# Adaptive-norm block: retention and differential attention heads, squared-ReLU MLP, final norm

A Trainium2 kernel in raw Bass, and a series of changes to it. Each change is traced through the code, then its result is given.

The kernel runs one transformer block over 512 tokens: a modulated norm, eight retention heads, eight differential-attention heads, an output projection, a second modulated norm, an MLP with a squared ReLU, and a final norm. Weights stream as chunks of eight 128x128 blocks. Most are split into a rounded half `w_hi` by ScalarE and a remainder `w_lo` by VectorE, and the tensor engine sums the products of the halves in PSUM. Each head is software-pipelined: the vector engine finishes one head's group norm while it prepares the next head's scores, and GpSimd forms remainders and powers. Counting semaphores order the engines, most with one count per chunk, head or tile, so a wait names how many increments must have happened.

## The inputs

The reference program's inputs, by name, type and shape:

~~~text
x: float32 [1, 512, 2048]
c: float32 [1, 2048]
w_ada: float32 [1, 2048, 12288]
b_ada: float32 [1, 12288]
norm1_w: float32 [1, 2048]
norm2_w: float32 [1, 2048]
w_in: float32 [1, 2048, 7168]
ret_gn_w: float32 [1, 1024]
diff_lq1: float32 [1, 64]
diff_lk1: float32 [1, 64]
diff_lq2: float32 [1, 64]
diff_lk2: float32 [1, 64]
diff_subln_w: float32 [1, 1024]
w_out: float32 [1, 2048, 2048]
w_mlp1: float32 [1, 2048, 8192]
w_mlp2: float32 [1, 8192, 2048]
final_norm_w: float32 [2048]
~~~

## The kernel

This version passes the check below. Parts that the changes do not touch are left out, as marked.

~~~python
from contextlib import ExitStack
import numpy as np
import concourse.bass as bass
from concourse import mybir
F32 = mybir.dt.float32
F32R = mybir.dt.float32r
BF16 = mybir.dt.bfloat16
ALU = mybir.AluOpType
ACT = mybir.ActivationFunctionType
AX_X = mybir.AxisListType.X
P128 = 128
D = 2048
TOK = 512
KT = D // P128
TB = TOK // P128
HD = 128
NRET = 8
NDIF = 8
DQK = HD // 2
FF = 4 * D
HALF = D // 2
NORM_EPS = 1e-6
GN_EPS = 1e-5
LAM_INIT = 0.8 - 0.6
QK_SCALE = float(DQK) ** -0.5
SQUARE_TOP = 1.8446e19
MEAN_TOP = 2.658e36
FLOOR = -3.0e38
LN_SCALE = 2.0 ** -64
BLOCKS = 8
CHUNK = BLOCKS * P128
NRAW = 4
NW = 2
NADA = 4
NADA_1 = 6
MLP_GROUPS = FF // P128 // BLOCKS
EARLY = 4
FIRST = KT
C_DIF = FIRST + 6 * EARLY + 8 * (NRET - 1 - EARLY)
C_OUT = C_DIF + 6 * NDIF
C_MLP = C_OUT + 2 * KT
PER_GROUP = 4 * BLOCKS
N_CHUNKS = C_MLP + PER_GROUP * MLP_GROUPS
A_RET = 4 * KT
N_ADA = 12 * KT
def ada_phase(h):
    if not isinstance(h, int):
        return Count(A_RET + 2 * (C_LOOP - COLS_8 * (EARLY + 1)), (2 * COLS_8, h))
    return Count(A_RET + 2 * (COLS_6 * (h - 1) if h <= EARLY else C_LAST))
ADA_6 = (0, 1, 1, 2, 0, 1)
ADA_8 = (1,) * 8
ADA_LAST = (0, 1, 1, 2, 0, 0)
COLS_6, COLS_8, COLS_LAST = sum(ADA_6), sum(ADA_8), sum(ADA_LAST)
C_LOOP = EARLY * COLS_6
C_LAST = C_LOOP + (NRET - 1 - EARLY) * COLS_8
C_GATE2 = C_LAST + COLS_LAST
assert C_GATE2 == 3 * KT
K_GROUPS = ((0,),) + tuple((k, k + 1) for k in range(1, KT - 1, 2)) + ((KT - 1,),)
GROUP_OF = {k: g for g, ks in enumerate(K_GROUPS) for k in ks}
WHOLE = tuple(range(1, KT, 2))
SPLIT = tuple(k for k in range(KT) if k not in WHOLE)
Y_SPLITS = ((2, 3, 4), (5, 6, 7), (8, 9), (10, 11, 12), (13, 14), (), (15,))
STRIP = [0, 512, 896, 1152]
STRIPS = 1280
ROWS = [0, 128, 384, 768]
V_B1, V_B, V_N1, V_N2, V_FIN, V_HEAD = 0, 32, 96, 112, 128, 144
N_VEC = 160
class Count:
    def __init__(self, base, *terms):
        self.base, self.terms = base, terms
    def __add__(self, n):
        return Count(self.base + n, *self.terms)
    def value(self, per=1, add=0):
        total = self.base // per + add
        for factor, register in self.terms:
            assert factor % per == 0
            total = (factor // per) * register + total
        return total
    def place(self, ring):
        assert all(factor % ring == 0 for factor, _ in self.terms)
        return self.base % ring
    def above(self, n):
        return bool(self.terms) or self.base >= n
def ada_place(a):
    if not a.above(A_RET):
        return a.base % NADA_1, a.base // NADA_1 + 1
    return a.place(NADA), a.value(NADA, 1 + -(-A_RET // NADA_1) - A_RET // NADA)
def made(s):
    if s.above(FIRST):
        return s.value(1, 1 - len(WHOLE))
    return SPLIT.index(s.base) + 1
def w_place(s):
    return (s + (KT - len(WHOLE))).place(NW) if s.above(FIRST) else SPLIT.index(s.base) % NW
# ... lines 94 to 99 left out
def block_kernel(nc, x_t, c, ada, weights, vecs, lams, rot, decay, ident_in, mask_in, out):
    with ExitStack() as ctx:
        def sb(name, shape, dt=F32):
            return ctx.enter_context(nc.sbuf_tensor(name, shape, dt))
        def sem(name):
            return ctx.enter_context(nc.semaphore(name))
# ... lines 106 to 110 left out
        act_lo = act_lo_at.enter_context(nc.sbuf_tensor("act_lo", [P128, KT, TOK], F32R))
# ... lines 112 to 134 left out
        def in_turn(*groups):
            made = []
            for i, group in enumerate(groups):
                stack = ctx if i == len(groups) - 1 else ExitStack()
                made += [stack.enter_context(nc.sbuf_tensor(name, shape, dt)) for name, shape, dt in group]
# ... lines 140 to 153 left out
        def square_at(m):
            return hf[:, m % 2] if m < KT and m % 4 >= 2 else sq[:, m % 2]
        heads = ExitStack()
        def sbh(name, shape, dt=F32):
            return heads.enter_context(nc.sbuf_tensor(name, shape, dt))
# ... lines 159 to 170 left out
        def ada_at(r):
            if r < NADA:
                return ada_sb[:, r]
            return prob[:].rearrange("p a b -> p (a b)")[:, (r - NADA) * HALF:(r - NADA + 1) * HALF]
# ... lines 175 to 186 left out
        scores_seen = sbh("scores_seen", [P128, 1])
        heads.close()
        u_hi = sb("u_hi", [P128, BLOCKS, TOK], F32R)
        u_lo = sb("u_lo", [P128, BLOCKS, TOK], F32R)
        relu = sb("relu", [P128, 2, TOK])
        usq = sb("usq", [P128, 2, TOK])
        bank = [ctx.enter_context(nc.psum_tensor(f"bank{i}", [P128, TOK], F32)) for i in range(8)]
        ps_a, ps_b, ps_c, ps_d = bank[4:8]
        c_landed, vec_landed = sem("c_landed"), sem("vec_landed")
        lam_landed, ident_landed, mask_landed = sem("lam_landed"), sem("ident_landed"), sem("mask_landed")
        rot_landed, decay_landed = sem("rot_landed"), sem("decay_landed")
        raw_landed = [sem(f"raw_landed{i}") for i in range(NRAW)]
        ada_landed = [sem(f"ada_landed{i}") for i in range(NADA_1)]
# ... lines 200 to 202 left out
        silu_ready, dot_done = sem("silu_ready"), sem("dot_done")
        mod_summed, mod_ready, scale_ready = sem("mod_summed"), sem("mod_ready"), sem("scale_ready")
        modr_summed, modr_ready = sem("modr_summed"), sem("modr_ready")
        lam_dotted, lam_exped, lam_ready = sem("lam_dotted"), sem("lam_exped"), sem("lam_ready")
        sq_ready, ssq_ready = sem("sq_ready"), sem("ssq_ready")
        mean_done, tok_v_ready, tok_r_ready = sem("mean_done"), sem("tok_v_ready"), sem("tok_r_ready")
        spread_done, r_all_ready = sem("spread_done"), sem("r_all_ready")
        hf_ready, h_ready = sem("hf_ready"), sem("h_ready")
        act_hi_ready, act_ready = sem("act_hi_ready"), sem("act_ready")
        q_read, k_read, q_ready, k_ready = sem("q_read"), sem("k_read"), sem("q_ready"), sem("k_ready")
        v_ready, gate_ready, y_ret_ready = sem("v_ready"), sem("gate_ready"), sem("y_ret_ready")
        v_summed, v_mean_ready = sem("v_summed"), sem("v_mean_ready")
        scores_done, scores2_done, strips_ready = sem("scores_done"), sem("scores2_done"), sem("strips_ready")
# ... lines 216 to 235 left out
        def _(sp):
# ... lines 237 to 294 left out
            for tb in range(TB):
                if tb < 3:
                    sp.wait_ge(scaled_v, tb + 1)
                else:
                    sp.wait_ge(scaled_s, 1)
                sp.dma_start(out[tb * P128:(tb + 1) * P128, :], rows_out[:, tb]).then_inc(out_written, 16)
            sp.wait_ge(out_written, 16 * TB)
        @block.tensor
        def _(pe):
            def split_products(pairs, s):
# ... lines 305 to 313 left out
                for i, acc, hi, _, _, last, _ in pairs:
                    mm = pe.matmul(acc[:], w_lo[:, w, i * P128:(i + 1) * P128], hi, start=False, stop=last)
                mm.then_inc(chunk_done, 1)
            def tile_chunk(s, b, half):
                split_products([(i, bank[b], act_hi[:, 8 * half + i], act_lo[:, 8 * half + i],
                                 half == 0 and i == 0, half == 1 and i == BLOCKS - 1, None)
                                for i in range(BLOCKS)], s)
            def first_chunk(k):
                split_products([(i, bank[i], act_hi[:, k], act_lo[:, k], k == 0, k == KT - 1,
                                 (act_ready, SPLIT.index(k) + 1) if i == 0 else None) for i in range(BLOCKS)], Count(k))
            def whole_chunk(k):
                pe.wait_ge(raw_landed[k % NRAW], 16 * (k // NRAW + 1))
                pe.wait_ge(h_ready, WHOLE.index(k) + 1)
                for i in range(BLOCKS):
                    mm = pe.matmul(bank[i][:], raw[:, k % NRAW, i * P128:(i + 1) * P128], xy[:, k],
                                   start=k == 0, stop=k == KT - 1)
                mm.then_inc(chunk_done, 1)
            def quad_chunk(s, j, ready0):
                split_products([(i, bank[i % 4], act_hi[:, 2 * j + i // 4], act_lo[:, 2 * j + i // 4],
                                 j == 0 and i < 4, j == 7 and i >= 4,
                                 (act_ready, ready0 + 2 * j + i // 4 + 1) if i % 4 == 0 else None)
                                for i in range(BLOCKS)], s)
            def token_scale(n):
                pe.wait_ge(ssq_ready, [KT, 2 * KT, 3 * KT][n - 1])
                for tb in range(TB):
                    mm = pe.matmul(ps_a[:, tb:tb + 1], ssq[:, tb * P128:(tb + 1) * P128], inv_d[:], start=True, stop=True)
                mm.then_inc(mean_done, 1)
                if n < 3:
                    pe.wait_ge(tok_r_ready, n)
                    for tb in range(TB):
                        mm = pe.matmul(ps_b[:, tb * P128:(tb + 1) * P128], tok_r[:, tb:tb + 1].broadcast_to([P128, P128]),
                                       ident, start=True, stop=True)
                    mm.then_inc(spread_done, 1)
            def exact_product(acc, stationary, moving, start=True, stop=True):
                pe.matmul(acc, stationary[0], moving[0], start=start, stop=False)
                pe.matmul(acc, stationary[0], moving[1], start=False, stop=False)
                return pe.matmul(acc, stationary[1], moving[0], start=False, stop=stop)
            def exact_turn(acc, hi, lo):
                pe.matmul(acc, hi, ident_r[:], start=True, stop=False)
                return pe.matmul(acc, lo, ident_r[:], start=False, stop=True)
            def ret_scores(hp):
                pe.wait_ge(q_ready, hp + 1)
                pe.wait_ge(k_ready, hp + 1)
                for jb, (acc, at) in enumerate([(ps_a, 0), (ps_b, 0), (ps_c, 0), (ps_c, 256)]):
                    n = TOK - jb * P128
                    keys = slice(jb * P128, (jb + 1) * P128)
                    mm = exact_product(acc[:, at:at + n], (k_hi[:, keys], k_lo[:, keys]),
                                       (q_hi[:, jb * P128:], q_lo[:, jb * P128:]))
                mm.then_inc(scores_done, 1)
            def dif_scores(hp, blocks, done):
                for ib, banks, at in blocks:
                    n = (ib + 1) * P128
                    queries = slice(ib * P128, (ib + 1) * P128)
                    for i, (q, k) in enumerate(((q_hi, k_hi), (q_hi, k_lo), (q_lo, k_hi))):
                        for comp, acc in enumerate(banks):
                            rows = slice(comp * DQK, (comp + 1) * DQK)
                            mm = pe.matmul(acc[:, at:at + n], q[rows, queries], k[rows, 0:n], start=i == 0, stop=i == 2)
                mm.then_inc(done, 1)
            def dif_scores1(hp):
                pe.wait_ge(q_ready, hp + 1)
                pe.wait_ge(k_ready, hp + 1)
                pe.wait_ge(ve_ready, hp)
                dif_scores(hp, [(3, (ps_a, ps_b), 0), (2, (ps_c, ps_d), 0)], scores_done)
            def dif_scores2(hp):
                pe.wait_ge(wide_read, hp - NRET + 1)
                dif_scores(hp, [(1, (ps_a, ps_b), 0), (0, (ps_a, ps_b), 256)], scores2_done)
            def turn_v(hp):
                pe.wait_ge(v_ready, hp + 1)
                for tb in range(TB):
                    tokens = slice(tb * P128, (tb + 1) * P128)
                    mm = exact_turn(ps_d[:, tokens], v_hi[:, tokens], v_lo[:, tokens])
                mm.then_inc(v_turned, 1)
            def turn_diff(hp):
                pe.wait_ge(diff_ready, hp - NRET + 1)
# ... lines 388 to 400 left out
            def head_var(hp):
                pe.wait_ge(sq_lo_ready, hp + 1)
                pe.matmul(ps_c[:], inv_hd[:], sq_hi, start=True, stop=False)
                pe.matmul(ps_c[:], inv_hd[:], sq_lo, start=False, stop=True).then_inc(var_done, 1)
            def turn_dif_v(hp):
                pe.wait_ge(prob_ready, hp - NRET + 1)
                turn_v(hp)
# ... lines 408 to 453 left out
            def up_tile(g, t, q, s):
                pe.wait_ge(bank_free[t], 4 * g + 4)
                pe.wait_ge(relu_ready, 8 * g + 4 * q + t - 3)
                for half in range(2):
                    tile_chunk(s + half, t, half)
            def down_tile(g, t, q, s, first_wait):
                pe.wait_ge(bank_free[t], 4 * g + 4 + q)
                split_products([(i, bank[t], u_hi[:, i], u_lo[:, i], i == 0, i == BLOCKS - 1,
                                 (u_ready, 8 * g + i + 1) if first_wait else None) for i in range(BLOCKS)], s)
            def up_group(g, s0):
                with pe.Fori(0, 2) as q:
                    for t in range(4):
                        up_tile(g, t, q, Count(s0.base + 2 * t, *s0.terms, (8, q)))
            def down_group(g, s0):
                with pe.Fori(0, 4) as q:
                    for t in range(4):
                        down_tile(g, t, q, Count(s0.base + t, *s0.terms, (4, q)), t == 0)
# ... lines 471 to 483 left out
            def turn_tile(m):
# ... lines 485 to 487 left out
                for tb in range(TB):
                    mm = pe.transpose(bank[4 + m % 2][:, tb * P128:(tb + 1) * P128],
                                      hf[:, m % 2, tb * P128:(tb + 1) * P128], ident)
                mm.then_inc(z_turned, 1)
            for m in range(KT):
                down_tile(g, m % 4, m // 4, s0 + (16 + m), m == 0)
# ... lines 494 to 499 left out
        def _(act):
            def round_w(s):
                r, w = s.place(NRAW), w_place(s)
                act.wait_ge(raw_landed[r], 16 * s.value(NRAW, 1))
                before = w_before(s)
                if before is not None:
                    act.wait_ge(chunk_done, before)
                nc.scalar.activation(w_hi[:, w], raw[:, r], ACT.Copy).then_inc(hi_ready, 1)
            def spread(n):
                act.wait_ge(spread_done, n)
                nc.scalar.activation(r_all, ps_b[:], ACT.Copy).then_inc(r_all_ready, 1)
            def modulated_hi(n, k):
                act.wait_ge(hf_ready, KT * n + k + 1)
                shift = mod1[:, k, 1:2] if n == 0 else modr[:, 1, k:k + 1]
                if n == 0 and k in WHOLE:
                    nc.scalar.activation(xy[:, k], hf[:, k % 2], ACT.Identity, bias=shift).then_inc(h_ready, 1)
                nc.scalar.activation(act_hi[:, k], hf[:, k % 2], ACT.Identity, bias=shift).then_inc(act_hi_ready, 1)
            def square_x(m, x_wait):
                act.wait_ge(*x_wait)
                ring = 4 if m < KT else 2
                if m % KT >= ring:
                    act.wait_ge(ssq_ready, m - ring + 1)
                nc.scalar.activation(square_at(m), xy[:, m % KT], ACT.Square).then_inc(sq_ready, 1)
            def take_gate(h, source, s_end):
                act.wait_ge(chunk_done, s_end.value())
                to = xy[:, NRET + h] if isinstance(h, int) else xy[:, bass.ds(h + NRET, 1)].squeeze(1)
                nc.scalar.activation(to, source[:], ACT.Silu).then_inc(gate_ready, 1)
            def take_v(h, s_end):
                act.wait_ge(chunk_done, s_end.value())
                nc.scalar.activation(v_hi[:], bank[2][:], ACT.Copy).then_inc(v_hi_ready, 1)
            def round_rotated(n, to):
                act.wait_ge(rotated, n)
                nc.scalar.activation(to[:], rot_a, ACT.Copy).then_inc(rotated_hi, 1)
            def take_v_tok(hp):
                act.wait_ge(v_turned, hp + 1)
                nc.scalar.activation(v_tok[:].rearrange("p a b -> p (a b)"), ps_d[:], ACT.Copy).then_inc(v_tok_ready, 1)
            def centre_v(hp):
                act.wait_ge(v_turned, hp + 1)
# ... lines 538 to 542 left out
            def take_o(hp):
# ... lines 544 to 546 left out
                if not isinstance(hp, int) or hp >= 1:
                    act.wait_ge(y_part_ready, hp)
                nc.scalar.activation(o_sb, ps_a[:], ACT.Copy).then_inc(o_ready, 1)
            def square_o(hp):
                act.wait_ge(o_ready, hp + 1)
                nc.scalar.activation(sq_hi, o_sb, ACT.Square, scale=0.5)
                nc.scalar.activation(sq_head, o_sb, ACT.Square, scale=0.5).then_inc(sq_head_ready, 1)
# ... lines 554 to 559 left out
            def rough_root(hp):
# ... lines 561 to 563 left out
                act.wait_ge(ln_ready, hp + 1)
                nc.scalar.activation(rs0, rs0, ACT.Exp, scale=-0.5, bias=ln_shift[:, 0:1]).then_inc(rs0_ready, 1)
            def softmax(hp, blocks, ready, done):
                act.wait_ge(ready, hp - NRET + 1)
# ... lines 568 to 576 left out
            def softmax1(hp):
                softmax(hp, [(3, (ps_a, ps_b), 0), (2, (ps_c, ps_d), 0)], ntop_ready, prob_ready)
            def softmax2(hp):
                softmax(hp, [(1, (ps_a, ps_b), 0), (0, (ps_a, ps_b), 256)], ntop2_ready, prob2_ready)
                second_term(hp)
# ... lines 582 to 603 left out
                square_x(m, (x_landed[m // 2], 16))
            act.dma_start(rot_sb[:, 0], rot[0, 0]).then_inc(rot_landed, 16)
            act.dma_start(rot_sb[:, 1], rot[0, 1]).then_inc(rot_landed, 16)
            act.dma_start(decay_sb[:], decay[0]).then_inc(decay_landed, 16)
            if 0 in SPLIT:
                round_w(Count(0))
            spread(1)
            for g, ks in enumerate(K_GROUPS):
                for k in ks:
                    modulated_hi(0, k)
                for k in K_GROUPS[g + 1] if g + 1 < len(K_GROUPS) else ():
                    if k in SPLIT:
                        round_w(Count(k))
# ... lines 617 to 636 left out
            def split_y(k):
                if k < NRET:
                    act.wait_ge(y_ret_ready, k + 1)
                else:
                    act.wait_ge(y_dif_ready, k - NRET + 1)
                nc.scalar.activation(act_hi[:, k], xy[:, k], ACT.Copy).then_inc(act_hi_ready, 1)
            take_v(NRET + NDIF - 1, Count(C_OUT))
            split_y(0)
# ... lines 645 to 657 left out
            for g in range(1, 4):
                for t in range(4):
                    for half in range(2 if (g, t) != (1, 0) else 1):
                        round_w(Count(C_OUT + 8 * g + 2 * t + half + (1 if (g, t) != (1, 0) else 2)))
                    m = 4 * g + t
                    square_x(KT + m, (bank_free[m % 4], m // 4 + 1))
            spread(2)
            modulated_hi(1, 0)
            modulated_hi(1, 1)
            for j in range(8):
                if j < 7:
                    modulated_hi(1, 2 * j + 2)
                    modulated_hi(1, 2 * j + 3)
# ... lines 671 to 684 left out
            def down_group(s0):
                with act.Fori(0, 4) as q:
                    for t in range(4):
                        round_w(Count(s0.base + t + 1, *s0.terms, (4, q)))
# ... lines 689 to 702 left out
                    round_w(Count(s0 + 17 + m))
                square_x(2 * KT + m, (bank_free[m % 4], 4 + 4 * g + m // 4 + 1))
                if m >= 2:
                    act.wait_ge(z_turned, m - 1)
                nc.scalar.activation(hf[:, m % 2], xy[:, m], ACT.Copy,
                                     scale=vec[:, V_FIN + m:V_FIN + m + 1]).then_inc(z_ready, 1)
            act.wait_ge(tok_r_ready, 3)
            act.wait_ge(tile_ready, KT)
            last = rows_out[:, 3]
            nc.scalar.activation(last, last, ACT.Copy, scale=tok_r[:, 3:4]).then_inc(scaled_s, 1)
        @block.vector
        def _(dve):
            def rest_w(s):
                r, w = s.place(NRAW), w_place(s)
                dve.wait_ge(hi_ready, made(s))
                nc.vector.tensor_tensor(w_lo[:, w], raw[:, r], w_hi[:, w].bitcast(F32), ALU.subtract).then_inc(lo_ready, 1)
            def dot_ada(a, to):
# ... lines 720 to 722 left out
                nc.vector.tensor_tensor_reduce(ada_at(r), ada_at(r), silu_c[:, half * HALF:(half + 1) * HALF],
                                               1.0, 0.0, ALU.mult, ALU.add, to).then_inc(dot_done, 1)
            def dots1(k, e):
                dot_ada(Count(4 * k + e), part1[:, k, e // 2, e % 2:e % 2 + 1])
            def modulation1(g):
                ks = slice(K_GROUPS[g][0], K_GROUPS[g][-1] + 1)
                n = len(K_GROUPS[g])
                dve.wait_ge(dot_done, 4 * ks.stop)
                nc.vector.tensor_tensor(sum1[:, 0:n], part1[:, ks, :, 0], part1[:, ks, :, 1], ALU.add).then_inc(mod_summed, 1)
                dve.wait_ge(mod_summed, g + 1)
                bias = vec[:, V_B1 + 2 * ks.start:V_B1 + 2 * ks.stop].rearrange("p (a b) -> p a b", b=2)
                nc.vector.tensor_tensor(mod1[:, ks], sum1[:, 0:n], bias, ALU.add).then_inc(mod_ready, 1)
                dve.wait_ge(mod_ready, g + 1)
                nc.vector.scalar_tensor_tensor(amul[:, 0, ks], mod1[:, ks, 0], 1.0,
                                               vec[:, V_N1 + ks.start:V_N1 + ks.stop], ALU.add, ALU.mult)\
                    .then_inc(scale_ready, 1)
            def token_mean(n):
                dve.wait_ge(mean_done, n)
                nc.vector.tensor_scalar(tok_v[:], ps_a[:, 0:TB], NORM_EPS, None, ALU.add).then_inc(tok_v_ready, 1)
            def normed(n, k):
                dve.wait_ge(scale_ready, GROUP_OF[k] + 1 if n == 0 else len(K_GROUPS) + 1)
                dve.wait_ge(r_all_ready, n + 1)
                if k >= 2 and n == 0 and k in WHOLE:
                    dve.wait_ge(act_hi_ready, k - 1)
                elif k >= 2:
                    dve.wait_ge(act_ready, 2 * KT + k - 1 if n else SPLIT.index(k - 2) + 1)
                nc.vector.scalar_tensor_tensor(hf[:, k % 2], xy[:, k], amul[:, n, k:k + 1], r_all, ALU.mult, ALU.mult)\
                    .then_inc(hf_ready, 1)
            def modulated_rest(n, k):
                shift = mod1[:, k, 1:2] if n == 0 else modr[:, 1, k:k + 1]
                dve.wait_ge(act_hi_ready, 2 * KT * n + k + 1)
                nc.vector.scalar_tensor_tensor(act_lo[:, k], hf[:, k % 2], shift, act_hi[:, k].bitcast(F32),
                                               ALU.add, ALU.subtract).then_inc(act_ready, 1)
            def whole_rest(k):
                dve.wait_ge(h_ready, WHOLE.index(k) + 1)
                dve.wait_ge(act_hi_ready, k + 1)
                nc.vector.tensor_tensor(act_lo[:, k], xy[:, k], act_hi[:, k].bitcast(F32), ALU.subtract).then_inc(act_ready, 1)
            def sum_square(m):
                dve.wait_ge(sq_ready, m + 1)
                if m % KT:
                    dve.wait_ge(ssq_ready, m)
                    nc.vector.tensor_tensor(ssq, ssq, square_at(m), ALU.add).then_inc(ssq_ready, 1)
                else:
                    nc.vector.tensor_copy(ssq, square_at(m)).then_inc(ssq_ready, 1)
            def rotate(h, src, s_end, read, is_k, dif):
                n = 2 * h + is_k
# ... lines 769 to 778 left out
                if dif:
                    nc.vector.stream_shuffle(rot_b, src[:], [(i + 8) % 16 if i < 16 else i for i in range(32)])\
                        .then_inc(read, 1)
                    dve.wait_ge(read, h + 1)
                    nc.vector.tensor_tensor(rot_b, rot_b, sin, ALU.mult).then_inc(turned, 1)
                    dve.wait_ge(turned, n - 2 * NRET + 1)
                else:
                    nc.vector.tensor_tensor(rot_b[0:64], src[64:128], sin[64:128], ALU.mult)
                    nc.vector.tensor_tensor(rot_b[64:128], src[0:64], sin[0:64], ALU.mult).then_inc(read, 1)
                    dve.wait_ge(read, h + 1)
                nc.vector.tensor_tensor(rot_a, rot_a, rot_b, ALU.add).then_inc(rotated, 1)
            def rotate_q(h, s_end, dif):
                rotate(h, bank[0], s_end, q_read, 0, dif)
            def rotate_k(h, s_end, dif):
                rotate(h, bank[1], s_end, k_read, 1, dif)
# ... lines 794 to 801 left out
            def rest_v(hp):
                dve.wait_ge(v_hi_ready, hp + 1)
                nc.vector.tensor_tensor(v_lo[:], bank[2][:], v_hi[:].bitcast(F32), ALU.subtract).then_inc(v_ready, 1)
            def means_of_v(hp):
                dve.wait_ge(v_turned, hp + 1)
                nc.vector.reduce_sum(v_sum[:], ps_d[:].rearrange("p (a b) -> p a b", a=TB), AX_X).then_inc(v_summed, 1)
                dve.wait_ge(v_summed, hp + 1)
                nc.vector.tensor_scalar(v_mean[:], v_sum[:], -1.0 / HD, None, ALU.mult).then_inc(v_mean_ready, 1)
            def var_eps(hp):
                dve.wait_ge(var_done, hp + 1)
                nc.vector.tensor_scalar(ve, ps_c[:], 4.0, GN_EPS, ALU.mult, ALU.add).then_inc(ve_ready, 1)
            def refine_root(hp):
                dve.wait_ge(rs0_ready, hp + 1)
                nc.vector.scalar_tensor_tensor(rs1, ve, -0.5, rs0, ALU.mult, ALU.mult).then_inc(newton, 1)
                dve.wait_ge(newton, 2 * hp + 1)
                nc.vector.tensor_tensor(rs1, rs1, rs0, ALU.mult).then_inc(newton, 1)
                dve.wait_ge(newton, 2 * hp + 2)
                nc.vector.scalar_tensor_tensor(rs1, rs1, 1.5, rs0, ALU.add, ALU.mult).then_inc(rs_ready, 1)
            def finish_ret(hp):
                refine_root(hp)
                dve.wait_ge(rs_ready, hp + 1)
                dve.wait_ge(gate_ready, hp + 1)
                if isinstance(hp, int):
                    weight, to, gate = vec[:, V_HEAD + hp:V_HEAD + hp + 1], xy[:, hp], xy[:, NRET + hp]
                else:
                    weight = vec[:, bass.ds(hp + V_HEAD, 1)]
                    to, gate = xy[:, bass.ds(hp, 1)].squeeze(1), xy[:, bass.ds(hp + NRET, 1)].squeeze(1)
                nc.vector.scalar_tensor_tensor(to, o_sb, weight, rs1, ALU.mult, ALU.mult).then_inc(y_part_ready, 1)
                dve.wait_ge(y_part_ready, hp + 1)
                nc.vector.tensor_tensor(to, to, gate, ALU.mult).then_inc(y_ret_ready, 1)
            def clamp_o(hp):
                dve.wait_ge(o_done, hp + 1)
                if not isinstance(hp, int) or hp > NRET:
                    dve.wait_ge(y_dif_ready, hp - NRET)
                nc.vector.tensor_scalar(o_sb, ps_a[:], SQUARE_TOP, -SQUARE_TOP, ALU.min, ALU.max).then_inc(o_ready, 1)
            def finish_dif(hp):
                refine_root(hp)
                dve.wait_ge(rs_ready, hp + 1)
                nc.vector.scalar_tensor_tensor(rs1, ve, MEAN_TOP, rs1, ALU.is_lt, ALU.mult).then_inc(root_gated, 1)
                dve.wait_ge(root_gated, hp - NRET + 1)
                weight = vec[:, V_HEAD + hp:V_HEAD + hp + 1] if isinstance(hp, int) else vec[:, bass.ds(hp + V_HEAD, 1)]
                to = xy[:, hp] if isinstance(hp, int) else xy[:, bass.ds(hp, 1)].squeeze(1)
                nc.vector.scalar_tensor_tensor(to, o_sb, weight, rs1, ALU.mult, ALU.mult).then_inc(y_dif_ready, 1)
            def row_tops(hp, blocks, scores, found, ready):
                dve.wait_ge(scores, hp + 1 if scores is scores_done else hp - NRET + 1)
# ... lines 847 to 856 left out
                cols = [t[:].rearrange("p (a b) -> p a b", a=2)[:, :, first:first + 2] for t in (ntop, top)]
                nc.vector.tensor_scalar(cols[0], cols[1], -QK_SCALE, None, ALU.mult).then_inc(ready, 1)
            def tops1(hp):
                row_tops(hp, [(3, (ps_a, ps_b), 0), (2, (ps_c, ps_d), 0)], scores_done, top_ready, ntop_ready)
            def tops2(hp):
                row_tops(hp, [(1, (ps_a, ps_b), 0), (0, (ps_a, ps_b), 256)], scores2_done, top2_ready, ntop2_ready)
            def factors(hp):
                n = hp - NRET + 1
                dve.wait_ge(prob2_ready, n)
                nc.vector.reciprocal(rtotal[:], total[:]).then_inc(rtotal_ready, 1)
                dve.wait_ge(rtotal_ready, n)
                dve.wait_ge(lam_ready, 1)
                nc.vector.tensor_scalar(r_first[:], rtotal[:, 4:8], neg_lam[:, 0:1], None, ALU.mult).then_inc(r_first_ready, 1)
            def combine(hp):
                dve.wait_ge(second_ready, hp - NRET + 1)
                for ib in range(TB):
                    cols = slice(ROWS[ib], ROWS[ib] + (ib + 1) * P128)
                    op = nc.vector.scalar_tensor_tensor(prob[:, 0, cols], prob[:, 0, cols], rtotal[:, ib:ib + 1],
                                                        prob[:, 1, cols], ALU.mult, ALU.add)
                op.then_inc(diff_ready, 1)
            def diff_strips(hp):
                dve.wait_ge(diff_turned, hp - NRET + 1)
                for acc, at, n in ((ps_a, STRIP[0], 512), (ps_b, STRIP[1], 384), (ps_c, STRIP[2], 384)):
                    op = nc.vector.tensor_copy(strips[:, at:at + n], acc[:, 0:n])
                op.then_inc(strips_ready, 1)
            def modulation_rest(a, part):
                for e in range(2):
                    dot_ada(a + e, partr[:, part, e:e + 1])
            def modulation_sum(n, col, width, dots):
                dve.wait_ge(dot_done, dots)
                nc.vector.tensor_tensor(sumr[:, 0:width], partr[:, 0:width, 0], partr[:, 0:width, 1], ALU.add)\
                    .then_inc(modr_summed, 1)
                dve.wait_ge(modr_summed, n)
                flat = modr[:].rearrange("p a b -> p (a b)")
                to = flat[:, bass.ds(col, width)] if not isinstance(col, int) else flat[:, col:col + width]
                bias = vec[:, bass.ds(col + V_B, width)] if not isinstance(col, int) else vec[:, V_B + col:V_B + col + width]
                nc.vector.tensor_tensor(to, sumr[:, 0:width], bias, ALU.add).then_inc(modr_ready, 1)
            def head_ret(h, s0, slots, dif=False):
                part = 0
# ... lines 896 to 913 left out
                        decay_strips(h - 1)
                first, end = ada_phase(h), ada_phase(h) + 2 * sum(slots)
                col = COLS_8 * h + (C_LOOP - COLS_8 * (EARLY + 1)) if not isinstance(h, int) else (first.base - A_RET) // 2
                modulation_sum(h, col, sum(slots), end.value())
            def head_dif(h, s0):
                for j in range(6):
                    if j == 0:
                        tops1(h - 1)
                    if j == 1:
                        tops2(h - 1)
                    if j == 3:
                        diff_strips(h - 1)
                    rest_w(s0 + (j + 1))
                    if j == 3 and not (isinstance(h, int) and h == NRET + 1):
                        finish_dif(h - 2)
                    if j == 0:
                        rest_v(h - 1)
                    if j == 1:
                        if isinstance(h, int) and h == NRET + 1:
                            finish_ret(h - 2)
                        factors(h - 1)
                    if j == 2:
                        combine(h - 1)
                        rotate_q(h, s0 + 2, True)
                    if j == 4:
                        clamp_o(h - 1)
                        rotate_k(h, s0 + 4, True)
                    if j == 5:
                        var_eps(h - 1)
            nc.vector.memset(ones[:], 1.0).then_inc(const_ready, 1)
            nc.vector.memset(inv_d[:], 1.0 / D).then_inc(const_ready, 1)
            dve.wait_ge(const_ready, 1)
            nc.vector.tensor_scalar(inv_hd[:], ones[:], 1.0 / HD, None, ALU.mult).then_inc(const_ready, 1)
            for m in range(KT):
                sum_square(m)
            dve.wait_ge(ident_landed, 16)
            nc.vector.tensor_copy(ident_r[:], v_tok[:, 0]).then_inc(const_ready, 1)
            dve.wait_ge(vec_landed, 16)
            dve.wait_ge(silu_ready, 1)
            dots1(0, 0)
            token_mean(1)
            dots1(0, 1)
            dots1(0, 2)
            dots1(0, 3)
            modulation1(0)
            for g, ks in enumerate(K_GROUPS):
                dots = [(k, e) for k in (K_GROUPS[g + 1] if g + 1 < len(K_GROUPS) else ()) for e in range(4)]
# ... lines 961 to 978 left out
                if g == 4:
# ... lines 980 to 984 left out
                    dif_w = vec[:, V_HEAD + NRET:V_HEAD + NRET + NDIF]
                    nc.vector.tensor_scalar(dif_w, dif_w, 1.0 - LAM_INIT, None, ALU.mult).then_inc(setup_ready, 1)
            rest_w(Count(FIRST))
            dve.wait_ge(lam_exped, 1)
# ... lines 989 to 1006 left out
            def split_y(k):
                dve.wait_ge(act_hi_ready, KT + k + 1)
                nc.vector.tensor_tensor(act_lo[:, k], xy[:, k], act_hi[:, k].bitcast(F32), ALU.subtract).then_inc(act_ready, 1)
            rest_v(NRET + NDIF - 1)
            split_y(0)
            split_y(1)
            hp = NRET + NDIF - 1
            for j in range(8):
                if j == 0:
                    tops1(hp)
                if j == 1:
                    tops2(hp)
                if j < 7:
                    rest_w(Count(C_OUT + j + 1))
                if j == 1:
                    factors(hp)
                if j == 2:
                    combine(hp)
                if j == 3:
                    diff_strips(hp)
                    finish_dif(hp - 1)
                if j == 4:
                    clamp_o(hp)
                if j == 5:
                    var_eps(hp)
                if j == 6:
                    finish_dif(hp)
# ... lines 1034 to 1038 left out
            def residual(part, m, t, s_end):
# ... lines 1040 to 1042 left out
                else:
                    to, gate_col = xy[:, bass.ds(m, 1)].squeeze(1), modr[:, part, bass.ds(m, 1)]
                nc.vector.scalar_tensor_tensor(to, bank[t][:], gate_col, to, ALU.mult, ALU.add).then_inc(bank_free[t], 1)
            def residual_out(m, s_end):
                dve.wait_ge(x_landed[m // 2], 32)
                residual(0, m, m % 4, s_end)
# ... lines 1049 to 1061 left out
                        n = m // 4 - 2
                        modulation_sum(NRET + 1 + n, C_GATE2 + 8 * n, 8, A_RET + 2 * C_GATE2 + 16 * (n + 1))
                    if m < 12:
                        for e in range(2):
                            col = 2 * (m - 4) + e
                            modulation_rest(Count(A_RET + 2 * (C_GATE2 + col)), col % 8)
            token_mean(2)
            for k in range(2):
                normed(1, k)
            for k in range(2):
                modulated_rest(1, k)
            for j in range(8):
                if j < 7:
# ... lines 1075 to 1079 left out
            def rest_u(g, i, t):
                n = 8 * g + i
                dve.wait_ge(relu_ready, n + 1)
                nc.vector.tensor_tensor(usq[:, t % 2], relu[:, t % 2], relu[:, t % 2], ALU.mult).then_inc(usq_ready, 1)
                dve.wait_ge(usq_ready, n + 1)
                dve.wait_ge(u_hi_ready, n + 1)
# ... lines 1086 to 1110 left out
            def take_tile(m):
                dve.wait_ge(z_turned, m + 1)
                nc.vector.tensor_copy(rows_out[:, :, m * P128:(m + 1) * P128],
                                      bank[4 + m % 2][:].rearrange("p (a b) -> p a b", a=TB)).then_inc(tile_ready, 1)
            for m in range(KT):
                if m < KT - 1:
                    rest_w(Count(s0 + 17 + m))
                residual(3, m, m % 4, Count(s0 + 17 + m))
                if m >= 1:
                    take_tile(m - 1)
                sum_square(2 * KT + m)
            take_tile(KT - 1)
            token_mean(3)
            dve.wait_ge(tok_r_ready, 3)
            dve.wait_ge(tile_ready, KT)
            for tb in range(3):
                tile = rows_out[:, tb]
                nc.vector.tensor_scalar(tile, tile, tok_r[:, tb:tb + 1], None, ALU.mult).then_inc(scaled_v, 1)
        @block.gpsimd
        def _(pool):
            def token_root(n):
                pool.wait_ge(tok_v_ready, n)
                nc.gpsimd.tensor_tensor(tok_r[:], tok_v[:], minus_half[:], ALU.pow).then_inc(tok_r_ready, 1)
            def rest_rotated(n, to_hi, to_lo, ready):
                pool.wait_ge(rotated_hi, n)
                nc.gpsimd.tensor_tensor(to_lo[:], rot_a, to_hi[:].bitcast(F32), ALU.subtract).then_inc(ready, 1)
            def rest_q(h):
                rest_rotated(2 * h + 1, q_hi, q_lo, q_ready)
            def rest_k(h):
                rest_rotated(2 * h + 2, k_hi, k_lo, k_ready)
            def square_rest(hp):
                pool.wait_ge(sq_head_ready, hp + 1)
                nc.gpsimd.tensor_tensor(sq_lo, sq_head, sq_hi.bitcast(F32), ALU.subtract).then_inc(sq_lo_ready, 1)
            nc.gpsimd.memset(ln_shift[:], 0.5 * float(np.log(LN_SCALE))).then_inc(half_ready, 1)
            nc.gpsimd.memset(minus_half[:], -0.5).then_inc(half_ready, 1)
            pool.wait_ge(half_ready, 2)
            token_root(1)
            rest_q(0)
            rest_k(0)
            for h in range(1, NRET + 1):
                rest_q(h)
                square_rest(h - 1)
                rest_k(h)
            for h in range(NRET + 1, NRET + NDIF):
                rest_q(h)
                square_rest(h - 1)
                rest_k(h)
            square_rest(NRET + NDIF - 1)
            token_root(2)
            token_root(3)
def blocks_of(w):
    k, m = w.shape
    return w.reshape(k // P128, P128, m // P128, P128).transpose(0, 2, 1, 3)
def tile_chunks(blocks, ms):
    n_k = blocks.shape[0]
    b = blocks[:, ms].reshape(n_k // BLOCKS, BLOCKS, len(ms), P128, P128)
    return b.transpose(2, 0, 3, 1, 4).reshape(-1, P128, CHUNK)
def first_chunks(blocks, ms):
    return blocks[:, ms].transpose(0, 2, 1, 3).reshape(-1, P128, CHUNK)
def quad_chunks(blocks, ms):
    b = blocks[:, ms].reshape(8, 2, 4, P128, P128)
    return b.transpose(0, 3, 1, 2, 4).reshape(-1, P128, CHUNK)
# ... lines 1173 to 1184 left out
def ada_rows(w_ada):
    cols = w_ada.T.reshape(6, KT, P128, 2, HALF).transpose(0, 1, 3, 2, 4)
    first = np.stack([cols[1], cols[0]], axis=1).reshape(-1, P128, HALF)
    rest = np.stack([cols[2], cols[3], cols[4], cols[5]]).reshape(-1, P128, HALF)
    return np.concatenate([first, rest])
def columns(v):
    return v.reshape(-1, P128).T
# ... lines 1192 to 1197 left out
def rotary_tables():
# ... lines 1199 to 1203 left out
    out[0, 0] = np.tile(np.cos(ang), (2, 1))
# ... lines 1205 to 1209 left out
    for at in (0, DQK):
        out[1, 0, at:at + rot_dim] = np.tile(np.cos(ang), (2, 1))
        out[1, 1, at:at + rot_dim] = np.concatenate([-np.sin(ang), np.sin(ang)])
    return out
def decay_tables():
    lg = np.log(np.float32(1.0) - np.float32(2.0) ** (np.float32(-5.0) - np.arange(NRET, dtype=np.float32)))
    rel = np.arange(TOK)[None, :] - np.arange(P128)[:, None]
    d = np.exp(np.maximum(rel, 0)[None] * lg.astype(np.float64)[:, None, None]) * float(HD) ** -0.5
    return np.where(rel[None] >= 0, d, 0.0).astype(np.float32)
def kernel(x, c, w_ada, b_ada, norm1_w, norm2_w, w_in, ret_gn_w, diff_lq1, diff_lk1, diff_lq2, diff_lk2,
# ... lines 1220 to 1237 left out
    aps = [nc.dram_tensor(name, a.shape, mybir.dt.from_np(a.dtype), kind="ExternalInput").ap()
           for name, a in arrays.items()]
    out = nc.dram_tensor("out", (TOK, D), F32, kind="ExternalOutput").ap()
# ... lines 1241 to 1244 left out
~~~

## The check

Each version is built for the chip and then run in the instruction-level simulator with its race detector on. The run must end, and the outputs must be finite and agree with the reference within bounds. A version can fail by a data race (a PSUM bank conflict among them), a semaphore race, a deadlock, NaN or inf, wrong values, a read of memory that it has not written, or a refusal by the build. The simulator fills memory that was never written with NaN and refuses most reads of bytes that still belong to an earlier tile.

## Change 1, to the kernel above

This one passes the check and is taken as given; a later change starts from it.

~~~diff
--- before.py
+++ after.py
@@ -1141,6 +1141,15 @@
             def square_rest(hp):
                 pool.wait_ge(sq_head_ready, hp + 1)
                 nc.gpsimd.tensor_tensor(sq_lo, sq_head, sq_hi.bitcast(F32), ALU.subtract).then_inc(sq_lo_ready, 1)
+            def refine_root(hp):
+                pool.wait_ge(rs0_ready, hp + 1)
+                nc.gpsimd.tensor_tensor(rs1, ve, rs0, ALU.mult).then_inc(newton, 1)
+                pool.wait_ge(newton, 3 * hp + 1)
+                nc.gpsimd.tensor_tensor(rs1, rs1, rs0, ALU.mult).then_inc(newton, 1)
+                pool.wait_ge(newton, 3 * hp + 2)
+                nc.gpsimd.tensor_scalar(rs1, rs1, -0.5, 1.5, ALU.mult, ALU.add).then_inc(newton, 1)
+                pool.wait_ge(newton, 3 * hp + 3)
+                nc.gpsimd.tensor_tensor(rs1, rs1, rs0, ALU.mult).then_inc(rs_ready, 1)
             nc.gpsimd.memset(ln_shift[:], 0.5 * float(np.log(LN_SCALE))).then_inc(half_ready, 1)
             nc.gpsimd.memset(minus_half[:], -0.5).then_inc(half_ready, 1)
             pool.wait_ge(half_ready, 2)
~~~

## Change 2, on top of change 1

~~~diff
--- before.py
+++ after.py
@@ -190,6 +190,7 @@
         u_lo = sb("u_lo", [P128, BLOCKS, TOK], F32R)
         relu = sb("relu", [P128, 2, TOK])
         usq = sb("usq", [P128, 2, TOK])
+        minus_half_wide = sb("minus_half_wide", row)
         bank = [ctx.enter_context(nc.psum_tensor(f"bank{i}", [P128, TOK], F32)) for i in range(8)]
         ps_a, ps_b, ps_c, ps_d = bank[4:8]
         c_landed, vec_landed = sem("c_landed"), sem("vec_landed")
@@ -206,7 +207,7 @@
         lam_dotted, lam_exped, lam_ready = sem("lam_dotted"), sem("lam_exped"), sem("lam_ready")
         sq_ready, ssq_ready = sem("sq_ready"), sem("ssq_ready")
         mean_done, tok_v_ready, tok_r_ready = sem("mean_done"), sem("tok_v_ready"), sem("tok_r_ready")
-        spread_done, r_all_ready = sem("spread_done"), sem("r_all_ready")
+        spread_done, r_all_ready, mean_spread = sem("spread_done"), sem("r_all_ready"), sem("mean_spread")
         hf_ready, h_ready = sem("hf_ready"), sem("h_ready")
         act_hi_ready, act_ready = sem("act_hi_ready"), sem("act_ready")
         q_read, k_read, q_ready, k_ready = sem("q_read"), sem("k_read"), sem("q_ready"), sem("k_ready")
@@ -810,15 +811,7 @@
             def var_eps(hp):
                 dve.wait_ge(var_done, hp + 1)
                 nc.vector.tensor_scalar(ve, ps_c[:], 4.0, GN_EPS, ALU.mult, ALU.add).then_inc(ve_ready, 1)
-            def refine_root(hp):
-                dve.wait_ge(rs0_ready, hp + 1)
-                nc.vector.scalar_tensor_tensor(rs1, ve, -0.5, rs0, ALU.mult, ALU.mult).then_inc(newton, 1)
-                dve.wait_ge(newton, 2 * hp + 1)
-                nc.vector.tensor_tensor(rs1, rs1, rs0, ALU.mult).then_inc(newton, 1)
-                dve.wait_ge(newton, 2 * hp + 2)
-                nc.vector.scalar_tensor_tensor(rs1, rs1, 1.5, rs0, ALU.add, ALU.mult).then_inc(rs_ready, 1)
             def finish_ret(hp):
-                refine_root(hp)
                 dve.wait_ge(rs_ready, hp + 1)
                 dve.wait_ge(gate_ready, hp + 1)
                 if isinstance(hp, int):
@@ -831,11 +824,8 @@
                 nc.vector.tensor_tensor(to, to, gate, ALU.mult).then_inc(y_ret_ready, 1)
             def clamp_o(hp):
                 dve.wait_ge(o_done, hp + 1)
-                if not isinstance(hp, int) or hp > NRET:
-                    dve.wait_ge(y_dif_ready, hp - NRET)
                 nc.vector.tensor_scalar(o_sb, ps_a[:], SQUARE_TOP, -SQUARE_TOP, ALU.min, ALU.max).then_inc(o_ready, 1)
             def finish_dif(hp):
-                refine_root(hp)
                 dve.wait_ge(rs_ready, hp + 1)
                 nc.vector.scalar_tensor_tensor(rs1, ve, MEAN_TOP, rs1, ALU.is_lt, ALU.mult).then_inc(root_gated, 1)
                 dve.wait_ge(root_gated, hp - NRET + 1)
@@ -917,20 +907,18 @@
                 modulation_sum(h, col, sum(slots), end.value())
             def head_dif(h, s0):
                 for j in range(6):
-                    if j == 0:
-                        tops1(h - 1)
-                    if j == 1:
-                        tops2(h - 1)
                     if j == 3:
                         diff_strips(h - 1)
                     rest_w(s0 + (j + 1))
-                    if j == 3 and not (isinstance(h, int) and h == NRET + 1):
-                        finish_dif(h - 2)
                     if j == 0:
+                        tops1(h - 1)
                         rest_v(h - 1)
                     if j == 1:
+                        tops2(h - 1)
                         if isinstance(h, int) and h == NRET + 1:
                             finish_ret(h - 2)
+                        else:
+                            finish_dif(h - 2)
                         factors(h - 1)
                     if j == 2:
                         combine(h - 1)
@@ -1012,19 +1000,18 @@
             split_y(1)
             hp = NRET + NDIF - 1
             for j in range(8):
+                if j < 7:
+                    rest_w(Count(C_OUT + j + 1))
                 if j == 0:
                     tops1(hp)
                 if j == 1:
                     tops2(hp)
-                if j < 7:
-                    rest_w(Count(C_OUT + j + 1))
-                if j == 1:
+                    finish_dif(hp - 1)
                     factors(hp)
                 if j == 2:
                     combine(hp)
                 if j == 3:
                     diff_strips(hp)
-                    finish_dif(hp - 1)
                 if j == 4:
                     clamp_o(hp)
                 if j == 5:
@@ -1160,11 +1147,14 @@
                 rest_q(h)
                 square_rest(h - 1)
                 rest_k(h)
+                refine_root(h - 1)
             for h in range(NRET + 1, NRET + NDIF):
                 rest_q(h)
                 square_rest(h - 1)
                 rest_k(h)
+                refine_root(h - 1)
             square_rest(NRET + NDIF - 1)
+            refine_root(NRET + NDIF - 1)
             token_root(2)
             token_root(3)
 def blocks_of(w):
~~~

The change moves `refine_root` from the vector engine to GpSimd, reorders `tops1`, `tops2`, `rest_w` and `finish_dif`, drops the `y_dif_ready` wait from `clamp_o`, and declares `minus_half_wide` and `mean_spread`. Two things are to be checked: whether `clamp_o` overwrites `o_sb` only after `finish_dif` has read it, and whether GpSimd writes `rs1` only after the previous head's last read of it.

In `head_dif(h)` the vector engine runs `finish_dif(h - 2)`, or `finish_ret(7)`, at `j == 1`, `combine(h - 1)` at `j == 2`, `diff_strips(h - 1)` at `j == 3` and `clamp_o(h - 1)` at `j == 4`. The last-head loop has the same order. `combine` raises `diff_ready`, `turn_diff` on the tensor engine waits for it, and `diff_strips` waits for `diff_turned`. VectorE's queue is a strict FIFO, as the Trainium skill's page "PSUM — Partial Sum Buffer" states, so that round trip puts the read of `o_sb` before `clamp_o` overwrites it.

On GpSimd `refine_root(hp)` waits for `rs0_ready` at `hp + 1`, which ScalarE's `rough_root(hp)` raises behind `take_o(hp)` or, from head 8 on, behind `square_o(hp)`, which waits for `o_ready` at `hp + 1`. For heads 1 to 7 `take_o(hp)` raises that after `y_part_ready` reaches `hp`, head `hp - 1`'s read of `rs1`. For later heads `clamp_o(hp)` raises it, behind the previous head's finish.

`newton` now gets three increments per head, all from GpSimd, against waits of `3 * hp + 1` to `3 * hp + 3`. `rs_ready` gets one per head, 16 in all.

Verdict: it passes the check.

Result: the version passed the check.

## Change 3, to the kernel above

~~~diff
--- before.py
+++ after.py
@@ -1016,9 +1016,7 @@
                     tops1(hp)
                 if j == 1:
                     tops2(hp)
-                if j < 7:
-                    rest_w(Count(C_OUT + j + 1))
-                if j == 1:
+                    finish_dif(hp - 1)
                     factors(hp)
                 if j == 2:
                     combine(hp)
~~~

In the vector engine's last-head loop, the change deletes the `rest_w` call and adds `finish_dif(hp - 1)` after `tops2(hp)` at `j == 1`, keeping the call at `j == 3`. Two things are to be checked: whether `w_lo` and `lo_ready` are supplied for every chunk the tensor engine consumes, and whether the increments of `newton`, `rs_ready` and `y_dif_ready` match the per-head counts waited for.

Step `j` of the last-head loop called `rest_w(Count(C_OUT + j + 1))`. `C_DIF` is 64 and `C_OUT` 112, so the seven deleted calls are chunks 113 to 119. `head_dif(15)` has `s0` = 106 and ends with `rest_w` of chunk 112, where `made` gives 112 + 1 - 8 = 105, so `lo_ready` stands at 105. Chunk 113 needs 106, because `split_products` reads its low half from `w_lo`.

Chunks alternate over `NW` = 2 slots. ScalarE can round 113 and 114, but chunk 115 needs 113's slot, free at `chunk_done` 114. `hi_ready` stops at 107, while `rest_w` for chunk 120 waits for 113. The tensor engine needs `lo_ready` from the vector engine, `rest_w` needs `hi_ready` from ScalarE, and ScalarE needs `chunk_done` from the tensor engine.

The second place is faulty too. A repeated `finish_dif(14)` finds `newton` already at 30, so its waits for 29 and 30 order nothing, and `y_dif_ready` counts head 14 twice. That repeat stands at `j == 3`, behind the wait for the tensor engine's `diff_turned`; chunk 113 was due at `j == 0`.

Verdict: it deadlocks.

Result: the version deadlocked.

~~~text
DeadlockException: Deadlock detected!
simulate(): machine quiescent with 40 timeline(s) still parked — deadlock:
  core 0 I-3175: parked on DeviceAcquire { device: Engine { engine: PE, component: WAIT_STAGE }, role: OTHER, parts: DeviceParts { mask: 65535, mode: 0 } }
  core 0 I-3175: parked on SemWait { wait: SyncWait { sync_type: semaphore, id: 126, ant_name: Some("lo_ready"), wait_mode: sem_ge_imm, wait_value: Some(106), wait_reg: None }, receive_overhead_ns: 29 }
  core 0 I-3176: parked on DeviceAcquire { device: Engine { engine: PE, component: WAIT_STAGE }, role: OTHER, parts: DeviceParts { mask: 65535, mode: 0 } }
  core 0 I-3177: parked on DeviceAcquire { device: Engine { engine: PE, component: WAIT_STAGE }, role: OTHER, parts: DeviceParts { mask: 65535, mode: 0 } }
[cut]
~~~

## Change 4, on top of change 2

~~~diff
--- before.py
+++ after.py
@@ -190,7 +190,6 @@
         u_lo = sb("u_lo", [P128, BLOCKS, TOK], F32R)
         relu = sb("relu", [P128, 2, TOK])
         usq = sb("usq", [P128, 2, TOK])
-        minus_half_wide = sb("minus_half_wide", row)
         bank = [ctx.enter_context(nc.psum_tensor(f"bank{i}", [P128, TOK], F32)) for i in range(8)]
         ps_a, ps_b, ps_c, ps_d = bank[4:8]
         c_landed, vec_landed = sem("c_landed"), sem("vec_landed")
@@ -336,6 +335,9 @@
                                 for i in range(BLOCKS)], s)
             def token_scale(n):
                 pe.wait_ge(ssq_ready, [KT, 2 * KT, 3 * KT][n - 1])
+                if n < 3:
+                    pe.matmul(ps_b[:], ones[:], ssq, start=True, stop=True).then_inc(spread_done, 1)
+                    return
                 for tb in range(TB):
                     mm = pe.matmul(ps_a[:, tb:tb + 1], ssq[:, tb * P128:(tb + 1) * P128], inv_d[:], start=True, stop=True)
                 mm.then_inc(mean_done, 1)
~~~

The change deletes `minus_half_wide` and makes `token_scale`, for `n < 3`, issue one matmul of `ones` and `ssq` into `ps_b`, increment `spread_done` and return. Two things are to be checked: whether `mean_done` reaches every count that `token_mean` waits for, and whether `ps_b` holds the reciprocal root of each token's mean square when `spread` copies it into `r_all`.

`mm.then_inc(mean_done, 1)` now stands behind `return` for `n` = 1 and 2. The vector engine's first 16 `sum_square` calls bring `ssq_ready` to 16, and `token_scale(1)` issues its one matmul and raises `spread_done`. The vector engine then reaches `token_mean(1)` and waits for `mean_done` at 1 with the count at 0. Only `token_scale(3)` could still raise it, and that waits for `ssq_ready` at 48. Sums 17 to 48 are queued behind `token_mean(1)`, so the vector engine and the tensor engine wait for each other.

The other engines follow. `tok_v_ready` stays at 0 and holds GpSimd in `token_root(1)`. `normed` never issues, `hf_ready` stays at 0, and ScalarE, past `spread(1)`, waits in `modulated_hi(0, 0)` for 1.

At the second place `ps_b` holds plain sums of squares, and `spread` copies them unchanged into `r_all`: no division by `D`, no `NORM_EPS`, no root. That would give wrong values, but `normed`, which multiplies by `r_all`, stands behind the blocked `token_mean(1)`, so the stop comes first.

Verdict: it deadlocks.

Result: the version deadlocked.

~~~text
DeadlockException: Deadlock detected!
simulate(): machine quiescent with 67 timeline(s) still parked — deadlock:
  core 0 I-5491: parked on SemWait { wait: SyncWait { sync_type: semaphore, id: 148, ant_name: Some("hf_ready"), wait_mode: sem_ge_imm, wait_value: Some(1), wait_reg: None }, receive_overhead_ns: 8 }
  core 0 I-5493: parked on DeviceAcquire { device: Engine { engine: Activation, component: WAIT_STAGE }, role: OTHER, parts: DeviceParts { mask: 65535, mode: 0 } }
  core 0 I-5495: parked on DeviceAcquire { device: Engine { engine: Activation, component: WAIT_STAGE }, role: OTHER, parts: DeviceParts { mask: 65535, mode: 0 } }
  core 0 I-5496: parked on DeviceAcquire { device: Engine { engine: Activation, component: WAIT_STAGE }, role: OTHER, parts: DeviceParts { mask: 65535, mode: 0 } }
[cut]
~~~
